# A change to a kernel

A Trainium2 kernel in raw Bass. Each change is traced through the code before it is run; then its result is given, and at the end why.

## The inputs

From the reference program:

~~~python
D_MODEL = 1024
BATCH = 1
SEQ = 512
DEPTH = 2
DEC_BATCH = 8
DEC_SEQ = 4
PAST_LEN = 2048
PAGE_SIZE = 128
HEAD_DIM = 64
EPS = 1e-6
ROPE_THETA = 10000.0
NEG_INF = -1e30
BIG = 1e9
FOX_HEADS = 8
FOX_WIDTH = FOX_HEADS * HEAD_DIM
FOX_QBLOCK = 128
FOX_GATE_BIAS = 4.0
POOL_WINDOWS = (2, 4, 8, 16)
POOL_GROUPS = len(POOL_WINDOWS)
POOL_WIDTH = D_MODEL - FOX_WIDTH
POOL_GROUP_CH = POOL_WIDTH // POOL_GROUPS
POOL_BUF = max(POOL_WINDOWS) - 1
AB_IN = 3 * FOX_WIDTH + FOX_HEADS + POOL_WIDTH
NSA_HEADS = D_MODEL // HEAD_DIM
NSA_KV_HEADS = 4
NSA_KV_WIDTH = NSA_KV_HEADS * HEAD_DIM
NSA_BRANCHES = 3
NSA_IN = NSA_HEADS * HEAD_DIM + 6 * NSA_KV_WIDTH + NSA_BRANCHES * NSA_HEADS
CMP_BLOCK = 32
CMP_STRIDE = 16
CMP_HIDDEN = 256
SEL_BLOCK = 64
SEL_TOPK = 16
WINDOW = 512
NSA_QBLOCK = 32
D_FF = ((8 * D_MODEL + 3 * 256 - 1) // (3 * 256)) * 256
N_AB = (DEPTH + 1) // 2
N_NSA = DEPTH // 2
kernel_name = 'fox_pool_nsa_adaln_decoder_step'
~~~

The reference program's inputs, by name, type and shape:

~~~text
x_prompt: float32 [1, 512, 1024]
x_sample: float32 [8, 4, 1024]
cache_fox_k: float32 [1, 160, 128, 8, 64]
cache_fox_v: float32 [1, 160, 128, 8, 64]
cache_fox_logf: float32 [1, 160, 128, 8]
state_pool: float32 [1, 8, 15, 512]
cache_nsa_kc: float32 [1, 160, 128, 4, 64]
cache_nsa_vc: float32 [1, 160, 128, 4, 64]
cache_nsa_ks: float32 [1, 160, 128, 4, 64]
cache_nsa_vs: float32 [1, 160, 128, 4, 64]
state_nsa_kw: float32 [1, 8, 512, 4, 64]
state_nsa_vw: float32 [1, 8, 512, 4, 64]
page_table: int32 [8, 16]
c_prompt: float32 [1, 1024]
c_sample: float32 [8, 1024]
w_mod: float32 [2, 1024, 6144]
b_mod: float32 [2, 6144]
norm_mix: float32 [2, 1024]
norm_ffn: float32 [2, 1024]
w_up: float32 [2, 1024, 5632]
w_down: float32 [2, 2816, 1024]
ab_w_in: float32 [1, 1024, 2056]
ab_b_fgate: float32 [1, 8]
ab_q_norm: float32 [1, 64]
ab_k_norm: float32 [1, 64]
ab_pool_map: float32 [1, 4, 128, 128]
ab_pool_scale: float32 [1, 512]
ab_w_out: float32 [1, 1024, 1024]
nsa_w_in: float32 [1, 1024, 2608]
nsa_b_gate: float32 [1, 48]
nsa_q_norm: float32 [1, 64]
nsa_k_norm: float32 [1, 3, 64]
nsa_cmp_pos_k: float32 [1, 32, 64]
nsa_cmp_w1_k: float32 [1, 2048, 256]
nsa_cmp_w2_k: float32 [1, 256, 64]
nsa_cmp_pos_v: float32 [1, 32, 64]
nsa_cmp_w1_v: float32 [1, 2048, 256]
nsa_cmp_w2_v: float32 [1, 256, 64]
nsa_w_out: float32 [1, 1024, 1024]
~~~

## The kernel

This version passes the check below. Parts that the changes do not touch are left out, as marked.

~~~python
from contextlib import ExitStack, contextmanager
import numpy as np
import concourse.bass as bass
from concourse import mybir
F32 = mybir.dt.float32
I32 = mybir.dt.int32
U32 = mybir.dt.uint32
F32R = mybir.dt.float32r
ALU = mybir.AluOpType
ACT = mybir.ActivationFunctionType
AX = mybir.AxisListType
ds = bass.ds
P = 128
D = 1024
KD = D // P
TP = 512
NB = 8
TS = 4
NS = NB * TS
NT = TP + NS
HALF = NT // 2
PT_TILES = TP // P
PAST = 2048
PAGE = 128
HD = 64
# ... lines 26 to 29 left out
FH = 8
DFF = 2816
KF = DFF // P
NSA_BR = 3
# ... lines 34 to 37 left out
NCMP_P = TP // STRIDE - 1
# ... lines 39 to 46 left out
FIRST = 94000
CONST = 6 * P + 2 * NT + 4 * RUN + PT_TILES * NCMP_P + 1 + NSEL + NS + 1
def meal_tile(tile):
    return tile[:, 0:512], tile[:, 512:].rearrange("p (s n) -> p s n", n=2048)
def take(engine, semaphore, value=1):
    engine.wait_ge(semaphore, value)
    engine.sem_clear(semaphore)
class Chain:
    def __init__(self, engine, semaphore):
        self.engine, self.semaphore = engine, semaphore
    def __call__(self, instruction):
        instruction.then_inc(self.semaphore, 1)
        self.engine.wait_ge(self.semaphore, 1)
        self.engine.sem_clear(self.semaphore)
class Kernel:
    def __init__(self, nc, ins, outs):
        self.nc, self.i, self.o = nc, ins, outs
        self.top = ExitStack()
        self.stages = 0
        self.ended = []
    @contextmanager
    def stage(self):
        nc = self.nc
        self.flush()
        self.stages += 1
        number = self.stages
        semaphores, made = ExitStack(), []
        with ExitStack() as held:
            def sb(name, shape, dt=F32):
                return held.enter_context(nc.sbuf_tensor(f"{name}_{number}", shape, dt))
            def sem(name):
                made.append(semaphores.enter_context(nc.semaphore(f"{name}_{number}")))
                return made[-1]
            yield sb, sem
        self.ended.append((semaphores, made))
    def flush(self):
        made = [s for _, m in self.ended for s in m]
# ... lines 84 to 97 left out
    def keep(self, name, shape, dt=F32):
        return self.top.enter_context(self.nc.sbuf_tensor(name, shape, dt))
    def setup(self, early_sem):
        nc, i = self.nc, self.i
        self.ps = self.top.enter_context(nc.psum_tensor("ps", [P, 8, 512], F32))
        ps = self.ps
# ... lines 104 to 108 left out
        self.ident, self.bd, self.rot, self.after, self.dmask = (part(P) for _ in range(5))
# ... lines 110 to 120 left out
        self.X = self.keep("X", [P, KD, NT])
        self.H = self.keep("H", [P, KD, NT])
# ... lines 123 to 127 left out
        self.root = self.beyond("Rfirst", [P, NT], EARLY - 4 * NT)[:, :]
# ... lines 129 to 131 left out
        X, VT, CT, CN = self.X, self.VT, self.CT, self.CN
        with self.stage() as (sb, sem):
# ... lines 134 to 137 left out
            silu, tr, xev, dc, vectors = sem("silu"), sem("tr"), sem("xev"), sem("dc"), sem("vectors")
            sums = {x: sem("x_" + x) for x in ("sq", "added")}
            root = dict(V=sb("V", [P, NT])[:, :], S=sb("S", [P, NT])[:, :], R=self.root, sem={x: sem("n_" + x) for x in ("ms", "v", "ln", "r")})
# ... lines 141 to 227 left out
    def beyond(self, name, shape, pad):
        with ExitStack() as held:
            if pad:
                held.enter_context(self.nc.sbuf_tensor(name + "_pad", [P, pad // 4], F32))
            return held.enter_context(self.nc.sbuf_tensor(name, shape, F32))
    def mod_work(self, name, sem, MR, W, rounds, banks):
        d = dict(rounds=rounds, banks=banks, slots=W.shape[1], W=W, MR=MR)
        d["full"] = [sem(f"{name}_full{n}") for n in range(d["slots"])]
        return d | {x: sem(f"{name}_{x}") for x in ("used", "rows", "turned", "added")}
# ... lines 237 to 266 left out
    def norm_tiles(self, sb, sem, l, which, spare, root=None):
        mod = self.mod
        if root is None:
            S, V, R = spare + [sb(x, [P, NT])[:, :] for x in ("S", "V", "R")[len(spare):]]
        else:
            S, V, R = None, None, root
        n = dict(V=V, R=R, S=S, A=sb("A", [P, KD, 9]), sem={x: sem("n_" + x) for x in self.NORM_SEMS})
        n["sh"] = mod[:, l, 24 * which:24 * which + 8, :]
        n["sc"] = mod[:, l, 24 * which + 8:24 * which + 16, :]
        n["gain"] = self.VT[:, 96 + 16 * which + 8 * l:96 + 16 * which + 8 * l + 8]
        return n
    SQUARES, SUM = 6, 7
    def square(self, act, n, k):
        if k >= 2:
            act.wait_ge(n["added"], k - 1)
        self.nc.scalar.activation(self.H[:, self.SQUARES if k else self.SUM, :], self.X[:, k, :], ACT.Square).then_inc(n["sq"], 1)
    def add_square(self, dve, link, n, k):
        dve.wait_ge(n["sq"], k + 1)
        link(self.nc.vector.tensor_tensor(self.H[:, self.SUM, :], self.H[:, self.SUM, :], self.H[:, self.SQUARES, :], ALU.add))
        dve.sem_inc(n["added"], 1)
    def root_act(self, act, n):
        nc, s = self.nc, n["sem"]
# ... lines 289 to 292 left out
    def root_pe(self, pe, n):
        for half in range(2):
            last = self.nc.tensor.matmul(self.ps[:, half, 0:HALF], self.ones, self.H[:, self.SUM, half * HALF:(half + 1) * HALF], start=True, stop=True)
        last.then_inc(n["sem"]["ms"], 1)
    def root_dve(self, dve, link, n, meanwhile):
        s, V = n["sem"], n["V"]
        dve.wait_ge(s["ms"], 1)
        link(self.nc.vector.tensor_scalar(V.rearrange("p (h n) -> p h n", h=2), self.ps[:, 0:2, 0:HALF], 1.0 / D, EPS, ALU.mult, ALU.add))
        dve.sem_inc(s["v"], 1)
# ... lines 302 to 308 stand in the diff
        act.wait_ge(s["decode"], 1)
        nc.scalar.copy(XH[:, :, TP:NT], H[:, :, TP:NT]).then_inc(s["x_high"], 1)
        for k in range(KD):
            act.wait_ge(s["h"], k + 1)
# ... lines 313 to 318 stand in the diff
    def norm_pe(self, pe, n, meal=None):
        for q in range(meal[1], meal[2]) if meal else ():
            self.mod_bite(pe, meal[0], q)
        if n["V"] is not None:
            self.root_pe(pe, n)
# ... lines 324 to 328 left out
    def norm_dve(self, dve, link, n, XH, XL, cut_first, meal=None):
        nc, ps, X, H, s = self.nc, self.ps, self.X, self.H, n["sem"]
# ... lines 331 to 343 left out
        def low(k):
            dve.wait_ge(s["x_high"], k + 2)
            nc.vector.scalar_tensor_tensor(XL[:, k, 0:TP], H[:, k, 0:TP], sh[:, k, 0:1], XH[:, k, 0:TP].bitcast(F32),
                                           ALU.add, ALU.subtract).then_inc(s["x_cut"], 1)
        for k in range(KD):
            nc.vector.scalar_tensor_tensor(H[:, k, 0:TP], X[:, k, 0:TP], A[:, k, 0:1], R[:, 0:TP], ALU.mult, ALU.mult).then_inc(s["h"], 1)
            if k == 0:
                dve.wait_ge(s["x_high"], 1)
                nc.vector.tensor_tensor(XL[:, :, TP:NT], H[:, :, TP:NT], XH[:, :, TP:NT].bitcast(F32), ALU.subtract).then_inc(s["x_cut"], 1)
# ... lines 353 to 357 left out
    def split(self, link, hi, lo, values):
        link(self.nc.vector.tensor_copy(hi, values))
        return self.nc.vector.tensor_tensor(lo, values, hi.bitcast(F32), ALU.subtract)
    def product(self, banks, w_hi, w_lo, x_hi, x_lo, first, last):
        for w, x, start, stop in ((w_hi, x_hi, first, False), (w_hi, x_lo, False, False), (w_lo, x_hi, False, last)):
# ... lines 363 to 369 stand in the diff
        raw_slots = 2 if K == KD else 1
# ... lines 371 to 377 stand in the diff
            free = [sem(f"w_free{s}") for s in range(raw_slots)]
            cut = [sem(f"w_cut{s}") for s in range(2)]
            used = [sem(f"w_used{s}") for s in range(2)]
            done = [sem(f"mm_done{m}") for m in range(2)]
            pfree = [sem(f"ps_free{m}") for m in range(2)]
            dc, x_high, x_cut, slices = sem("dc"), sem("x_high"), sem("x_cut"), sem("w_slices")
            GROUPS = [range(a, min(a + 4, KL)) for a in range(0, KL, 4)]
            if beside:
                beside.tiles(sb, sem, n_)
            sums = {x: sem("x_" + x) for x in ("new", "sq", "added")} if squares else None
            with nc.Block() as block:
                @block.sync
                def _(sp):
                    def load(j, part):
                        s = part % raw_slots
                        sp.dma_start(RAW[:, s, :, :], w[part * KL * P:(part + 1) * KL * P, ds(j * 256, 256)]
                                     .rearrange("(k p) n -> p k n", p=P)).then_inc(full[s], 16)
                    for s in range(raw_slots):
                        sp.sem_inc(free[s], 1)
# ... lines 397 to 419 left out
                            pe.wait_ge(n_["sem"]["x_cut"], k + 2)
# ... lines 421 to 463 left out
                def _(act):
# ... lines 465 to 468 left out
                    for k in range(0 if norm or made else K):
                        nc.scalar.copy(XH[:, k, :], x[:, k, :]).then_inc(x_high, 1)
                    for j in range(blocks):
                        for m in range(2 if residual is None else 0):
                            take(act, done[m])
                            if m == 1:
                                act.sem_inc(used[1], 1)
                            nc.scalar.copy(out[:, 2 * j + m, :].rearrange("p (h n) -> p h n", h=2),
                                           ps[:, 2 * m:2 * m + 2, 0:HALF]).then_inc(pfree[m], 1)
                        for m in range(2 if squares else 0):
                            act.wait_ge(sums["new"], 2 * j + m + 1)
                            self.square(act, sums, 2 * j + m)
                        if beside:
                            beside.scalar(act, j)
# ... lines 483 to 488 stand in the diff
                            dve.wait_ge(first[1], 16)
                        else:
                            take(dve, full[0], 16)
                        for ks in GROUPS:
# ... lines 493 to 498 stand in the diff
                        s = part % raw_slots
                        take(dve, full[s], 16)
                        take(dve, used[part])
                        link(self.split(link, WH[:, part, :, :], WL[:, part, :, :], RAW[:, s, :, :]))
                        dve.sem_inc(cut[part], 1)
                        dve.sem_inc(free[s], 1)
                    def add_block(c):
                        X, l, g = self.X, *residual
                        for m in range(2):
                            take(dve, done[m])
                            if m == 1:
                                dve.sem_inc(used[1], 1)
                            chunk = 2 * c + m
                            if squares and chunk >= 2:
                                self.add_square(dve, link, sums, chunk - 1)
                            gate = self.mod[:, l, ds(chunk + g, 1), 0:1].rearrange("p a b -> p (a b)")
                            gate_s = self.mod[:, l, ds(chunk + g, 1), 1:9].rearrange("p a b -> p (a b)")
                            for a, b, bank in ((0, HALF, 0), (HALF, TP, 1)):
                                xc = X[:, ds(chunk, 1), a:b].rearrange("p a n -> p (a n)")
                                nc.vector.scalar_tensor_tensor(xc, ps[:, 2 * m + bank, 0:b - a], gate, xc, ALU.mult, ALU.add)
                            link(nc.vector.tensor_tensor(tmp[:, :].rearrange("p (b t) -> p b t", b=NB),
                                                         ps[:, 2 * m + 1, TP - HALF:HALF].rearrange("p (b t) -> p b t", b=NB),
                                                         gate_s.unsqueeze(2).to_broadcast([P, NB, TS]), ALU.mult))
                            xs = X[:, ds(chunk, 1), TP:NT].rearrange("p a n -> p (a n)")
                            link(nc.vector.tensor_tensor(xs, xs, tmp[:, :], ALU.add))
                            dve.sem_inc(pfree[m], 1)
                            if squares:
# ... lines 526 to 531 stand in the diff
                            add_block(c)
                        if beside:
                            beside.vector(dve, link, c)
                    dve.sem_inc(used[1], 1)
                    if norm:
# ... lines 537 to 663 stand in the diff
            Y = sb("Y", [P, 5, D])
            tr, ev, st = sem("tr"), sem("ev"), sem("y_stored")
            with nc.Block() as block:
                @block.tensor
                def _(pe):
# ... lines 669 to 678 left out
                def _(dve):
                    for t in range(5):
                        w = P if t < 4 else NS
                        for half in range(2):
                            dve.wait_ge(tr, 2 * t + half + 1)
                            nc.vector.tensor_copy(Y[0:w, t, half * 512:(half + 1) * 512], ps[0:w, (2 * t + half) % 8, :]).then_inc(ev, 1)
# ... lines 685 to 688 left out
                        sp.dma_start(self.o["y_prompt"][0, t * P:(t + 1) * P, :], Y[:, t, :]).then_inc(st, 16)
                    sp.wait_ge(ev, 10)
                    sp.dma_start(self.o["y_sample"].rearrange("b t d -> (b t) d"), Y[0:NS, 4, :]).then_inc(st, 16)
                    sp.wait_ge(st, 80)
def newton(nc, link, r, v, t):
# ... lines 694 to 699 stand in the diff
        self.sums = PT[:, 9, :]
        self.XF, self.L, self.A, self.M = (PT[0:FH, n, :] for n in (10, 11, 12, 13))
        self.G = PT[:, 14:16, :].rearrange("p c n -> p (c n)")[:, 0:NB * PAGE].rearrange("p (b t) -> p b t", b=NB)
    def tiles(self, sb, sem, norm):
        self.norm = norm["sem"]
# ... lines 705 to 709 left out
    def load(self, sp):
        sp.dma_start(self.WF[:, :, :], self.k.i["ab_w_in"][:, 2048:2056].rearrange("(k p) n -> p k n", p=P)).then_inc(self.w_in, 16)
        sp.dma_start(self.FB[:, :], self.k.i["ab_b_fgate"].rearrange("o (h x) -> (o h) x", x=1)).then_inc(self.w_in, 16)
# ... lines 713 to 723 left out
        nc, ps, k_ = self.k.nc, self.k.ps, self.k
# ... lines 725 to 747 left out
        nc, ps = self.k.nc, self.k.ps
# ... lines 749 to 757 left out
    def vector(self, dve, link, j):
        nc, ps, k = self.k.nc, self.k.ps, self.k
        XF, A, L, M, NC, EP, G, TOT, LT = self.XF, self.A, self.L, self.M, self.NC, self.EP, self.G, self.TOT, self.LT
# ... lines 761 to 798 left out
class Gates:
    M = NSA_BR * 16
    def __init__(self, kernel, GT, GB):
        self.k, self.GT, self.GB = kernel, GT, GB
    def tiles(self, sb, sem, norm):
        self.norm = norm["sem"]
        self.WG, self.BG, self.G, self.DG = sb("WG", [P, KD, self.M]), sb("BG", [self.M, 1]), sb("G", [self.M, NT]), sb("DGt", [self.M, self.M, NS])
        self.w_in, self.nb, self.pre, self.ex, self.g, self.tr, self.mm = (sem("bg_" + n) for n in ("w_in", "nb", "pre", "ex", "g", "tr", "mm"))
    def load(self, sp):
        sp.dma_start(self.WG[:, :, :], self.k.i["nsa_w_in"][:, 2560:2560 + self.M].rearrange("(k p) n -> p k n", p=P)).then_inc(self.w_in, 16)
        sp.dma_start(self.BG[:, :], self.k.i["nsa_b_gate"].rearrange("o (h x) -> (o h) x", x=1)).then_inc(self.w_in, 16)
# ... lines 810 to 813 left out
    def tensor(self, pe, j):
        nc, ps, M = self.k.nc, self.k.ps, self.M
# ... lines 816 to 823 left out
        if j == 4:
# ... lines 825 to 829 left out
            flat = self.DG[:, :, :].rearrange("p c n -> p (c n)")
# ... lines 831 to 839 left out
    def vector(self, dve, link, j):
        nc, ps, M, G = self.k.nc, self.k.ps, self.M, self.G
# ... lines 842 to 851 left out
        if j == 5:
            dve.wait_ge(self.tr, 1)
            link(nc.vector.tensor_copy(self.GT[:, :, :], ps[:, 7, 0:PT_TILES * M].rearrange("p (t c) -> p t c", c=M)))
            first = self.GT[:, 0, :].rearrange("p (h r) -> p h r", r=NSA_BR)[:, :, 0]
# ... lines 856 to 858 left out
class Mixers(Kernel):
    def head_norm(self, PT, tiles, rope, loads=None, meal=None):
        nc, ps, CT = self.nc, self.ps, self.CT
# ... lines 862 to 866 left out
        with self.stage() as (sb, sem):
            SQ = sb("SQ", [P, RING, NT])
            V, R, T = sb("V", [P, NT]), sb("R", [P, NT]), sb("T", [P, NT])
            SUM, SPREAD, SAME = sb("SUM", [P, J, 32]), sb("SPREAD", [P, J, P]), sb("SAMEh", [P, 32])
            if rope:
                ROT, TA, TB = sb("ROT", [P, len(gains), P]), sb("TA", [P, 3, NT]), sb("TB", [P, 2, NT])
            made, sq, summed, v, ln, r, root, turned, b_done, rows, spread, scaled, added, dc = (sem("hn_" + n) for n in (
# ... lines 874 to 876 left out
            def halves(x):
                return x.rearrange("p (h n) -> p h n", h=2)
            with nc.Block() as block:
# ... lines 880 to 896 left out
                def _(pe):
                    def sums(j):
# ... lines 899 to 989 left out
    def to_tokens(self, PT, first, n, TOK, ring):
        nc, ps = self.nc, self.ps
        with self.stage() as (sb, sem):
# ... lines 993 to 998 left out
            def copy(engine, start):
                for u in range(start, len(units), 2):
                    t, q = units[u]
                    w = P if t < 4 else NS
                    engine.wait_ge(tr, u + 1)
                    dst, src = TOK[0:w, t, q * 512:(q + 1) * 512], ps[0:w, u % ring, :]
                    if start == 0:
                        nc.scalar.copy(dst, src).then_inc(ev[0], 1)
                    else:
                        nc.vector.tensor_copy(dst, src).then_inc(ev[1], 1)
# ... lines 1009 to 1024 left out
    def store_tokens(self, sp, TOK, stores, st):
        o, count = self.o, 0
        for name, c, width, row in stores:
            sp.dma_start(o[name + "_p"][0, 0].rearrange("(t p) h d -> p t (h d)", p=P), TOK[:, 0:4, c:c + width]).then_inc(st, 16)
            rows = o[name + "_s"][0].rearrange("b t h d -> b t (h d)")
# ... lines 1030 to 1037 left out
        nc, ps, i, o, H = self.nc, self.ps, self.i, self.o, self.H
# ... lines 1039 to 1135 left out
class PastAttention:
    R, PAGES, QUARTERS, SLOTS, BY_SP, FIRST = FH * TS, PAST // PAGE, 4, 7, 2, 5
    S, TURN, OUT, STATS = 4, 5, 6, 7
    SPREAD, SUM, NEW = 128, 129, 192
    def __init__(self, kernel, sb, sem, PT, TOK, NC, EP, first, stored, valued):
        R = self.R
        self.rows_free = ((stored, 64), (valued, 1))
        self.rows = TOK[:, 0:PT_TILES, :].rearrange("p t c -> p (t c)").rearrange("p (s a f) -> p s a f", s=2, a=self.QUARTERS)
        self.k, self.PT, self.NC, self.EP, self.first = kernel, PT, NC, EP, first
# ... lines 1145 to 1152 left out
        self.LEAST, self.ROW, self.W = sb("LEAST", [1, R]), sb("ROW", [1, P]), sb("W", [P, 3])
# ... lines 1154 to 1156 left out
        self.sp_full, self.pool_full = ([sem(f"fd_{n}_full{s}") for s in range(self.SLOTS)] for n in ("sp", "pool"))
        self.used, self.queries, self.scores, self.maxima, self.probs = (sem("fd_" + n) for n in ("used", "queries", "scores", "maxima", "probs"))
        self.turned, self.turned_out, self.new_turned, self.new_out, self.pv, self.o_out, self.o_turned, self.heads_out = (sem("fd_" + n) for n in (
            "turned", "turned_out", "new_turned", "new_out", "pv", "o_out", "o_turned", "heads_out"))
        self.m_turned, self.row_ready, self.row_exp, self.spread, self.weighed, self.summed, self.share_read, self.dc = (sem("fd_" + n) for n in (
            "m_turned", "row_ready", "row_exp", "spread", "weighed", "summed", "share_read", "dc"))
# ... lines 1163 to 1169 left out
    def load(self, engine, parity, k):
        kind, b, n = self.groups[k]
        if k >= self.SLOTS:
            engine.wait_ge(self.used, k - self.SLOTS + 1)
        elif k >= self.FIRST:
            for signal, value in self.rows_free:
                engine.wait_ge(signal, value)
        pages = self.k.i["cache_fox_k"] if kind == "k" else self.k.i["cache_fox_v"][0].rearrange("n t h d -> n t (h d)")
        for a in range(parity, self.QUARTERS, 2):
            at = b * self.PAGES + self.PER * a + n
            page = engine.value_load(self.k.pages[0:1, at:at + 1], min_val=0, max_val=self.k.n_pages - 1)
            engine.dma_start(self.slot(k)[:, a, :], pages[ds(page, 1), :, :].rearrange("a p f -> p (a f)")).then_inc(
                (self.pool_full if parity and k >= self.BY_SP else self.sp_full)[k % self.SLOTS], 16)
    def sp(self, sp, store):
        at = CONST + self.PAGES * self.R
# ... lines 1185 to 1211 left out
        nc, ps, R, PER, QUARTERS = self.k.nc, self.k.ps, self.R, self.PER, self.QUARTERS
        S, TURN, OUT, STATS = self.S, self.TURN, self.OUT, self.STATS
# ... lines 1214 to 1302 left out
        nc, ps = self.k.nc, self.k.ps
# ... lines 1304 to 1338 left out
        nc, ps, H, R = self.k.nc, self.k.ps, self.k.H, self.R
        QUARTERS, PT, QBA, SAME, NM, RS, SN, ROW, LEAST, W, O = self.QUARTERS, self.PT, self.QBA, self.SAME, self.NM, self.RS, self.SN, self.ROW, self.LEAST, self.W, self.O
        link = Chain(dve, self.dc)
# ... lines 1342 to 1415 left out
    def prompt_tiles(self, sb, sem, n_units, key_slots, fixed=None):
        T = dict(QS=sb("QS", [P, 4, TP], F32R), P3=sb("P3", [P, 4, TP]), PTB=sb("PTB", [P, 3, PT_TILES, P]),
                 NM=sb("NM", [P, n_units]), RC=sb("RC", [P, 2, PT_TILES]), O=sb("O", [P, 2, PT_TILES, P]), T=sb("T", [P, 2, PT_TILES, HD]),
                 PC=sb("PC", [P, 3, P]))
# ... lines 1420 to 1424 left out
    def prompt_attention(self, T, sems, groups, heads, keysets, outs, setup_dve, store, beside=None, values_act=None):
        nc, ps = self.nc, self.ps
# ... lines 1427 to 1439 left out
        place = {n: s for s, (kind, n) in enumerate(items) if kind == "unit"}
        out_place = {c: s for s, (kind, c) in enumerate(items) if kind == "out"}
        made = [sum(1 for kind, _ in items[:s] if kind) for s in range(len(items) + 1)]
# ... lines 1443 to 1453 left out
        for k, K in enumerate(keysets):
# ... lines 1455 to 1507 left out
                            pe.wait_ge(sems["added"], adds[done])
# ... lines 1509 to 1589 left out
                link = Chain(dve, sems["dc"])
# ... lines 1591 to 1629 left out
                            link(nc.vector.tensor_tensor(share, share, G["gate"], ALU.mult))
# ... lines 1631 to 1636 left out
                                dve.wait_ge(sems["added"], adds[g] - 2)
# ... lines 1638 to 1657 left out
                            pool.wait_ge(sems["added"], summed)
# ... lines 1659 to 1671 left out
                            pool.wait_ge(sems["added"], summed)
# ... lines 1673 to 1675 left out
                        nc.gpsimd.tensor_tensor(dst, dst, T2[:, adds[g] % 2, :, :], ALU.add).then_inc(sems["added"], 1)
# ... lines 1677 to 1681 left out
        nc, H = self.nc, self.H
# ... lines 1683 to 1733 left out
        keep = 512 - TS
# ... lines 1735 to 1742 left out
        nc, ps = self.nc, self.ps
# ... lines 1744 to 1836 left out
            dve.sem_inc(s["gh"], 1)
    def cmp_out(self, pe, s, c, v, n):
        nc, ps = self.nc, self.ps
# ... lines 1840 to 1854 left out
        nc, ps, n = self.nc, self.ps, TP // STRIDE
# ... lines 1856 to 1891 left out
        nc, H = self.nc, self.H
# ... lines 1893 to 1930 left out
        nc, ps, i = self.nc, self.ps, self.i
# ... lines 1932 to 1940 left out
        order = {job: n for n, job in enumerate(jobs)}
# ... lines 1942 to 1948 left out
        RAW = KS[:, :, :, :].rearrange("p s n f -> p s (n f)")
# ... lines 1950 to 2158 left out
        nc, ps, i, H = self.nc, self.ps, self.i, self.H
# ... lines 2160 to 2554 left out
    half = HD // 2
# ... lines 2556 to 2615 left out
~~~

## The check

Each version is built for the chip and then run in the instruction-level simulator with its race detector on. The run must end, and the outputs must be finite and agree with the reference within bounds. A version can fail by a data race, a semaphore race, a deadlock, NaN or inf, wrong values, a read of memory that it has not written, or a refusal by the build. The simulator fills memory that was never written with NaN and refuses most reads of bytes that still belong to an earlier tile. The race detector takes semaphore waits and drains, with what follows from them, as order. Queue order serves between TensorE's matmuls and transposes, except in the row-tile case below; on another engine it does not order a compute instruction's write after an earlier compute instruction's read, whatever the distance. It also counts as data races, when nothing orders them, two engines on one PSUM bank and 32-partition quadrant, reads included; two matmuls from different row tiles of one tiling mode into one bank and quadrant; and two Pool instructions in which different Q7 cores both read or both write the same 16 partitions, the cores being counted from each operand's start partition. A wait on an engine's compute instruction covers its earlier compute instructions. Most reads of SBUF or PSUM bytes last written under another tensor's name are refused, padding included.

## Change 1, to the kernel above

~~~diff
--- before.py
+++ after.py
@@ -302,7 +302,7 @@
         meanwhile()
         dve.wait_ge(s["r"], 1)
         newton(self.nc, link, n["R"], V, n["S"])
-    def norm_act(self, act, n, XH, keep, meal=None):
+    def norm_act(self, act, n, XH, keep, meal=None, between={}):
         nc, H, s = self.nc, self.H, n["sem"]
         if n["V"] is not None:
             self.root_act(act, n)
@@ -313,6 +313,8 @@
             nc.scalar.activation(XH[:, k, 0:TP], H[:, k, 0:TP], ACT.Identity, bias=n["sh"][:, k, 0:1]).then_inc(s["x_high"], 1)
             if meal and k == 1 and meal[3] == KD:
                 self.mod_rows(act, meal[0], meal[3] // KD - 1)
+            if k in between:
+                between[k]()
         for k in range(KD if keep else 0):
             act.wait_ge(s["x_cut"], k + 2)
             nc.scalar.activation(H[:, k, 0:TP], H[:, k, 0:TP], ACT.Identity, bias=n["sh"][:, k, 0:1]).then_inc(s["kept"], 1)
@@ -363,7 +365,7 @@
             for n in range(2):
                 mm = self.nc.tensor.matmul(self.ps[:, banks + n, 0:HALF], w, x[:, n * HALF:(n + 1) * HALF], start=start, stop=stop)
         return mm
-    def linear(self, name, w, K, blocks, x=None, out=None, residual=None, norm=None, first=None, meal=None, more=None, beside=None, squares=False, root=None):
+    def linear(self, name, w, K, blocks, x=None, out=None, residual=None, norm=None, first=None, meal=None, more=None, beside=None, squares=False, root=None, into=None):
         nc, ps = self.nc, self.ps
         KL = K // 2
         made = isinstance(x, tuple)
@@ -371,7 +373,8 @@
         with self.stage() as (sb, sem):
             RAW = sb("RAW" + name, [P, raw_slots, KL, 256])
             WH, WL = sb("WH" + name, [P, 2, KL, 256], F32R), sb("WL" + name, [P, 2, KL, 256], F32R)
-            XH, XL = x if made else (sb("XH" + name, [P, K, NT], F32R), sb("XL" + name, [P, K, NT], F32R))
+            XH = x[0] if made else sb("XH" + name, [P, K, NT], F32R)
+            XL = x[1] if made else sb("XL" + name, [P, K, NT], F32R) if into is None else into
             tmp = sb("tmp" + name, [P, NS])
             n_ = self.norm_tiles(sb, sem, *norm, [out[:, 2 * blocks - x, :] for x in (1, 2, 3)], root) if norm else None
             full = [sem(f"w_full{s}") for s in range(raw_slots)]
@@ -483,6 +486,10 @@
                 @block.vector
                 def _(dve):
                     link = Chain(dve, dc)
+                    def cut_x(ks):
+                        for k in ks:
+                            dve.wait_ge(x_high, k + 1)
+                            nc.vector.tensor_tensor(XL[:, k, :], x[:, k, :], XH[:, k, :].bitcast(F32), ALU.subtract).then_inc(x_cut, 1)
                     def cut_first():
                         raw = first[0] if first else RAW[:, 0, :, :]
                         if first:
@@ -493,6 +500,8 @@
                             k = slice(ks[0], ks[-1] + 1)
                             link(self.split(link, WH[:, 0, k, :], WL[:, 0, k, :], raw[:, k, :]))
                             dve.sem_inc(slices, 1)
+                            if into is not None:
+                                cut_x(ks)
                         if not first:
                             dve.sem_inc(free[0], 1)
                     def cut_weights(part):
@@ -526,6 +535,8 @@
                                 dve.sem_inc(sums["new"], 1)
                     def round_(c, more):
                         cut_weights(1)
+                        if into is not None and c == 0:
+                            cut_x(range(KL, K))
                         if more:
                             cut_weights(0)
                         if residual is not None:
@@ -537,127 +548,132 @@
                         self.norm_dve(dve, link, n_, XH, XL, cut_first, meal)
                     else:
                         cut_first()
-                    for k in range(0 if norm or made else K):
-                        dve.wait_ge(x_high, k + 1)
-                        nc.vector.tensor_tensor(XL[:, k, :], x[:, k, :], XH[:, k, :].bitcast(F32), ALU.subtract).then_inc(x_cut, 1)
+                    if not (norm or made) and into is None:
+                        cut_x(range(K))
                     for c in range(blocks):
                         round_(c, c + 1 < blocks)
                     if squares:
                         self.add_square(dve, link, sums, KD - 1)
     def swiglu(self, l, meal=None, more=None):
         nc, ps, H = self.nc, self.ps, self.H
-        up = self.i["w_up"][l].rearrange("(k p) (u n) -> p k u n", p=P, u=2)
+        up = self.i["w_up"][l].rearrange("(k p) (u n) -> p u k n", p=P, u=2)
         down = self.i["w_down"][l]
-        with self.stage() as (sb_a, sem_a):
-            GH, GL = sb_a("GH", [P, KF, NT], F32R), sb_a("GL", [P, KF, NT], F32R)
+        with self.stage() as (_, sem_a):
             DOWN = H[:, :, :].rearrange("p k n -> p (k n)")[:, 0:KF // 2 * 256].rearrange("p (k n) -> p k n", k=KF // 2)
             down_in = sem_a("down_in")
             with self.stage() as (sb, sem):
-                RAW, WH, WL = sb("RAWup", [P, 2, KD, P]), sb("WHup", [P, 2, KD, P], F32R), sb("WLup", [P, 2, KD, P], F32R)
+                G = sb("G", [P, KF, NT])
+                SG = sb("SG", [P, NT])[:, :]
+                n_ = self.norm_tiles(sb, sem, l, 1, [SG])
+                E, S = sb("Eup", [P, 3, HALF])[:, :, :], sb("Sup", [P, 4, 4 * P])[:, :, :]
+                TH, TL = sb("THup", [P, 3, 4, HALF], F32R)[:, :, :, :], sb("TLup", [P, 3, 4, HALF], F32R)[:, :, :, :]
+                WH, WL = sb("WHup", [P, 8, 4, P], F32R)[:, :, :, :], sb("WLup", [P, 8, 4, P], F32R)[:, :, :, :]
                 XH, XL = sb("XHup", [P, KD, NT], F32R), sb("XLup", [P, KD, NT], F32R)
-                SG = sb("SG", [P, NT])
-                n_ = self.norm_tiles(sb, sem, l, 1, [SG[:, :]])
-                full = [sem(f"up_w_full{u}") for u in range(2)]
-                free = [sem(f"up_w_free{u}") for u in range(2)]
-                cut = [sem(f"up_w_cut{u}") for u in range(2)]
-                w_used = sem("up_w_used")
-                gate_done = [sem(f"gate_done{s}") for s in range(2)]
-                up_done = [sem(f"up_done{s}") for s in range(2)]
-                silu_done, silu_used, dc = sem("silu_done"), sem("silu_used"), sem("dc")
-                used = [sem(f"pair_used{s}") for s in range(2)]
+                seven = Seven(self, sem, "up", WH, WL, S, E, XH, XL, TH, TL,
+                              [G[:, a:a + 4, :].rearrange("p c n -> p (c n)") for a in (KF - 4, KF - 8)])
+                silu, used = sem("up_silu"), seven.used
                 with nc.Block() as block:
                     @block.sync
                     def _(sp):
-                        def load(c, u):
-                            sp.dma_start(RAW[:, u, :, :], up[:, :, u, ds(c * P, P)]).then_inc(full[u], 16)
                         for u in range(2):
-                            load(0, u)
+                            seven.load(sp, u, up)
                         if more:
                             more(sp)
-                        with sp.Fori(1, KF) as c:
-                            for u in range(2):
-                                take(sp, free[u])
-                                load(c, u)
+                        for u in range(2, KF):
+                            seven.load(sp, u, up)
+                        sp.wait_ge(seven.cut, seven.read(KF - 1))
                         sp.dma_start(DOWN, down[0:KF // 2 * P, 0:256].rearrange("(k p) n -> p k n", p=P)).then_inc(down_in, 16)
                     @block.tensor
                     def _(pe):
-                        def chunk(s, u, k):
-                            return self.product(4 * s + 2 * u, WH[:, u, k, :], WL[:, u, k, :], XH[:, k, :], XL[:, k, :], k == 0, k == KD - 1)
-                        def pair(s):
-                            take(pe, used[s])
-                            for u, done in ((0, gate_done), (1, up_done)):
-                                take(pe, cut[u])
-                                for k in range(KD):
-                                    last = chunk(s, u, k)
-                                last.then_inc(done[s], 1)
                         self.norm_pe(pe, n_, meal)
-                        take(pe, used[0])
-                        for u in range(2):
-                            take(pe, cut[u])
+                        pe.wait_ge(seven.cut, 1)
                         for k in range(KD):
                             pe.wait_ge(n_["sem"]["x_cut"], k + 2)
-                            for u, done in ((0, gate_done), (1, up_done)):
-                                last = chunk(0, u, k)
-                                if k == KD - 1:
-                                    last.then_inc(done[0], 1)
+                            last = seven.eight(0, k)
                             if k == 3:
                                 self.norm_turn(pe, meal)
-                        pair(1)
-                        with pe.Fori(1, KF // 2) as j:
-                            for s in range(2):
-                                pair(s)
+                        last.then_inc(seven.done, 1)
+                        if meal:
+                            pe.wait_ge(meal[0]["added"], 1)
+                        pe.wait_ge(seven.cut, 2)
+                        for k in range(KD):
+                            last = seven.eight(1, k, (0,))
+                        last.then_inc(seven.done, 1)
+                        for k in range(KD):
+                            last = seven.eight(1, k, (1,))
+                        last.then_inc(seven.done, 1)
+                        for u in range(2, KF):
+                            seven.products(pe, u)
                     @block.scalar
                     def _(act):
-                        act.sem_inc(silu_used, 1)
-                        self.norm_act(act, n_, XH, False, meal)
-                        with act.Fori(0, KF // 2) as j:
-                            for s in range(2):
-                                take(act, gate_done[s])
-                                act.sem_inc(w_used, 1)
-                                take(act, silu_used)
-                                nc.scalar.activation(SG[:, :].rearrange("p (h n) -> p h n", h=2), ps[:, 4 * s:4 * s + 2, 0:HALF],
-                                                     ACT.Silu).then_inc(silu_done, 1)
+                        def gate(u):
+                            if u < 2:
+                                act.wait_ge(seven.done, 1 + u)
+                                if u == 1:
+                                    act.wait_ge(used, 1)
+                                nc.scalar.activation(SG.rearrange("p (h n) -> p h n", h=2), ps[:, 4 * u:4 * u + 2, 0:HALF], ACT.Silu).then_inc(silu, 1)
+                            else:
+                                act.wait_ge(seven.sums, 3 * (u - 1))
+                                nc.scalar.activation(SG, SG, ACT.Silu).then_inc(silu, 1)
+                        self.norm_act(act, n_, XH, True, meal, {2: lambda: seven.high_eight(act, 0), 5: lambda: seven.high_eight(act, 1)})
+                        gate(0)
+                        seven.high_sums_of_x(act, (0, 1))
+                        seven.high_first(act, 2)
+                        seven.high_mid(act, 2)
+                        seven.high_sums_of_x(act, (2, 3))
+                        gate(1)
+                        seven.high_end(act, 2)
+                        for u in range(2, KF):
+                            seven.high_last(act, u)
+                            seven.keep_first(act, u)
+                            if u + 1 < KF:
+                                seven.high_first(act, u + 1)
+                            seven.keep_rest(act, u)
+                            if u + 1 < KF:
+                                seven.high_mid(act, u + 1)
+                                seven.high_end(act, u + 1)
+                            gate(u)
                     @block.vector
                     def _(dve):
-                        link = Chain(dve, dc)
-                        def cut_weights(u):
-                            take(dve, full[u], 16)
-                            if u == 0:
-                                take(dve, w_used)
-                            link(self.split(link, WH[:, u, :, :], WL[:, u, :, :], RAW[:, u, :, :]))
-                            dve.sem_inc(cut[u], 1)
-                            dve.sem_inc(free[u], 1)
+                        link = Chain(dve, seven.dc)
                         def cut_first():
-                            for u in range(2):
-                                take(dve, full[u], 16)
-                                link(self.split(link, WH[:, u, :, :], WL[:, u, :, :], RAW[:, u, :, :]))
-                                dve.sem_inc(cut[u], 1)
-                                dve.sem_inc(free[u], 1)
-                        def pair(c, s):
-                            gh, gl = (g[:, ds(c, 1), :].rearrange("p a n -> p (a n)") for g in (GH, GL))
-                            take(dve, silu_done)
-                            halves = SG[:, :].rearrange("p (h n) -> p h n", h=2)
-                            link(nc.vector.tensor_tensor(halves, halves, ps[:, 4 * s + 2:4 * s + 4, 0:HALF], ALU.mult))
-                            dve.sem_inc(used[s], 1)
-                            link(self.split(link, gh, gl, SG[:, :]))
-                            dve.sem_inc(silu_used, 1)
-                        def round_(j, more):
-                            for s in range(2):
-                                if s == 0 or more:
-                                    cut_weights(0)
-                                take(dve, up_done[s])
-                                if s == 0 or more:
-                                    cut_weights(1)
-                                pair(2 * j + s, s)
-                        dve.sem_inc(used[0], 1)
+                            seven.cut_eight(dve, link)
+                        def up_times_gate(u):
+                            dve.wait_ge(silu, u + 1)
+                            if u < 2:
+                                dve.wait_ge(seven.done, 1 if u == 0 else 3)
+                                nc.vector.tensor_tensor(G[:, u, :].rearrange("p (h n) -> p h n", h=2), SG.rearrange("p (h n) -> p h n", h=2),
+                                                        ps[:, 4 * u + 2:4 * u + 4, 0:HALF], ALU.mult).then_inc(used, 1)
+                            else:
+                                dve.wait_ge(seven.done, seven.after(u, 6))
+                                nc.vector.tensor_tensor(G[:, u, HALF:NT], SG[:, HALF:NT], G[:, u, HALF:NT], ALU.mult)
+                                nc.vector.tensor_tensor(G[:, u, 0:HALF], SG[:, 0:HALF], ps[:, 4 * (u % 2), 0:HALF], ALU.mult).then_inc(used, 1)
                         self.norm_dve(dve, link, n_, XH, XL, cut_first, meal)
-                        if meal:
-                            dve.wait_ge(meal[0]["added"], 1)
-                        dve.sem_inc(used[1], 1)
-                        with dve.Fori(0, KF // 2 - 1) as j:
-                            round_(j, True)
-                        round_(KF // 2 - 1, False)
-            self.linear("dn", down, KF, 4, (GH, GL), residual=(l, 40), first=(DOWN, down_in), squares=(l == 0))
+                        seven.low_eight(dve)
+                        seven.sums_of_x(dve, link, n_["sem"]["kept"])
+                        up_times_gate(0)
+                        seven.low_sums_of_x(dve, (0, 1))
+                        seven.sums_of_w(dve, link, 2)
+                        seven.low_first(dve, 2)
+                        seven.low_mid(dve, 2)
+                        seven.low_sums_of_x(dve, (2, 3))
+                        seven.low_end(dve, 2)
+                        for u in range(2, KF):
+                            up_times_gate(u - 1)
+                            if u + 1 < KF:
+                                seven.sums_of_w(dve, link, u + 1)
+                            seven.low_last(dve, u)
+                            if u + 1 < KF:
+                                seven.low_first(dve, u + 1)
+                                seven.low_mid(dve, u + 1)
+                            seven.add_right(dve, u, SG[:, HALF:NT], G[:, u, HALF:NT])
+                            if u + 1 < KF:
+                                seven.low_end(dve, u + 1)
+                            seven.add_left(dve, u, SG[:, 0:HALF])
+                        up_times_gate(KF - 1)
+            with self.stage() as (sb, _):
+                GL = sb("GL", [P, KF, NT], F32R)
+                self.linear("dn", down, KF, 4, G, residual=(l, 40), first=(DOWN, down_in), squares=(l == 0), into=GL)
     def finish(self):
         nc, ps, X = self.nc, self.ps, self.X
         with self.stage() as (sb, sem):
@@ -694,6 +710,175 @@
     link(nc.vector.tensor_tensor(t, r, r, ALU.mult))
     link(nc.vector.scalar_tensor_tensor(t, t, -0.5, v, ALU.mult, ALU.mult))
     link(nc.vector.scalar_tensor_tensor(r, t, 1.5, r, ALU.add, ALU.mult))
+class Seven:
+    A11, A12, S1, A22, S2, S4, S3 = range(7)
+    PLACES = 4, 7, 5, 6
+    def __init__(self, kernel, sem, name, WH, WL, S, E, XH, XL, TH, TL, slots):
+        self.k, self.nc, self.ps = kernel, kernel.nc, kernel.ps
+        self.WH, self.WL, self.S, self.E, self.XH, self.XL, self.TH, self.TL = WH, WL, S, E, XH, XL, TH, TL
+        H = kernel.H[:, :, :].rearrange("p k n -> p (k n)")
+        self.slots = [x[:, 0:2048].rearrange("p (u k n) -> p u k n", u=2, k=KD) for x in slots + [H[:, 0:2048], H[:, 2048:4096]]]
+        self.full = [sem(f"{name}_w_full{s}") for s in range(2)]
+        self.high, self.cut, self.summed, self.done, self.kept, self.sums, self.used, self.x_sums, self.x_high, self.x_cut, self.dc = (
+            sem(f"{name}_{x}") for x in ("w_high", "w_cut", "w_summed", "done", "kept", "sums", "used", "x_sums", "x_sums_high", "x_sums_cut", "dc"))
+    def raw(self, u):
+        return self.slots[u % 2 + (2 if u >= 4 else 0)]
+    def after(self, u, i):
+        return 3 + 7 * (u - 2) + i + 1
+    def half(self, X, k, h):
+        return X[:, 4 * k:4 * k + 4, h * HALF:(h + 1) * HALF]
+    def load(self, sp, u, w):
+        if u in (4, 5):
+            sp.wait_ge(self.x_cut, 4)
+        elif u >= 2:
+            sp.wait_ge(self.cut, self.read(u - 2))
+        for a in range(2):
+            sp.dma_start(self.raw(u)[:, a, :, :], w[:, a, :, u * P:(u + 1) * P]).then_inc(self.full[u % 2], 16)
+    def read(self, u):
+        return u + 1 if u < 2 else 4 * u - 2
+    def raw_there(self, engine, u):
+        engine.wait_ge(self.full[u % 2], 32 * (u // 2 + 1))
+    def eight(self, u, k, rows=(0, 1)):
+        for a in rows:
+            place = 2 * a + k // 4 if u == 0 else self.PLACES[2 * a + k // 4]
+            last = self.k.product(4 * u + 2 * a, self.WH[:, place, k % 4, :], self.WL[:, place, k % 4, :], self.XH[:, k, :], self.XL[:, k, :],
+                                  k == 0, k == KD - 1)
+        return last
+    def operand(self, X, T, i):
+        return (self.half(X, 0, 0), T[:, 0], T[:, 1], self.half(X, 1, 1), T[:, 2], self.half(X, 1, 0), self.half(X, 0, 1))[i]
+    def products(self, pe, u):
+        bank = 4 * (u % 2)
+        order = ((self.A11, 0, True), (self.S1, 2, True), (self.S2, 0, False), (self.S4, 2, False), (self.S3, 0, False), (self.A12, 1, True), (self.A22, 0, False))
+        for i, (w, b, start) in enumerate(order):
+            if i == 0:
+                pe.wait_ge(self.used, u - 1)
+            if i in (0, 1, 3, 5):
+                pe.wait_ge(self.cut, 2 + 4 * (u - 2) + (1, 2, 0, 3, 0, 4)[i])
+            if i in (2, 3, 4):
+                pe.wait_ge(self.kept, 3 * (u - 2) + i - 1)
+            if i == 6:
+                pe.wait_ge(self.sums, 3 * (u - 2) + 2)
+            if u == 2 and i in (1, 2, 4, 6):
+                pe.wait_ge(self.x_cut, (0, 1, 2, 0, 3, 0, 4)[i])
+            xh, xl = self.operand(self.XH, self.TH, i), self.operand(self.XL, self.TL, i)
+            for k in range(4):
+                for n, (wt, x) in enumerate(((self.WH, xh), (self.WH, xl), (self.WL, xh))):
+                    last = self.nc.tensor.matmul(self.ps[:, bank + b, 0:HALF], wt[:, w, k, :], x[:, k, :], start=start and k == 0 and n == 0,
+                                                 stop=k == 3 and n == 2, skip_group_check=True)
+            last.then_inc(self.done, 1)
+    def eighth(self, W, a):
+        return (W[:, 4:8:3] if a == 0 else W[:, 5:7]).rearrange("p s k n -> p s (k n)")
+    def raw_parts(self, u, a):
+        return self.raw(u)[:, a].rearrange("p (s k) n -> p s (k n)", s=2)
+    def cut_eight(self, dve, link):
+        self.raw_there(dve, 0)
+        for a in range(2):
+            link(self.nc.vector.tensor_copy(self.WH[:, 2 * a:2 * a + 2].rearrange("p s k n -> p s (k n)"), self.raw_parts(0, a)))
+            link(self.nc.vector.tensor_tensor(self.WL[:, 2 * a:2 * a + 2].rearrange("p s k n -> p s (k n)"), self.raw_parts(0, a),
+                                              self.WH[:, 2 * a:2 * a + 2].rearrange("p s k n -> p s (k n)").bitcast(F32), ALU.subtract))
+        dve.sem_inc(self.cut, 1)
+    def high_eight(self, act, a):
+        if a == 0:
+            self.raw_there(act, 1)
+        self.nc.scalar.copy(self.eighth(self.WH, a), self.raw_parts(1, a)).then_inc(self.high, 1)
+    def low_eight(self, dve):
+        for a in range(2):
+            dve.wait_ge(self.high, a + 1)
+            last = self.nc.vector.tensor_tensor(self.eighth(self.WL, a), self.raw_parts(1, a), self.eighth(self.WH, a).bitcast(F32), ALU.subtract)
+        last.then_inc(self.cut, 1)
+    def x_sum(self, t):
+        return self.half(self.k.H, *((0, 0), (1, 1), (0, 1), (1, 0))[t])
+    def x_part(self, X, T, t):
+        return T[:, t] if t < 3 else self.half(X, 0, 1)
+    def sums_of_x(self, dve, link, kept):
+        t1, t2, t3, t4 = (self.x_sum(t) for t in range(4))
+        v = self.nc.vector
+        dve.wait_ge(kept, 4)
+        link(v.tensor_tensor(t1, t3, t1, ALU.subtract))
+        dve.sem_inc(self.x_sums, 1)
+        dve.wait_ge(kept, KD)
+        link(v.tensor_tensor(t3, t2, t3, ALU.subtract))
+        link(v.tensor_tensor(t2, t2, t1, ALU.subtract))
+        dve.sem_inc(self.x_sums, 1)
+        v.tensor_tensor(t4, t4, t2, ALU.subtract).then_inc(self.x_sums, 1)
+    def high_sums_of_x(self, act, which):
+        for t in which:
+            act.wait_ge(self.x_sums, (1, 2, 3, 3)[t])
+            if t == 3:
+                act.wait_ge(self.done, 3)
+            self.nc.scalar.copy(self.x_part(self.XH, self.TH, t), self.x_sum(t)).then_inc(self.x_high, 1)
+    def low_sums_of_x(self, dve, which):
+        for t in which:
+            dve.wait_ge(self.x_high, t + 1)
+            self.nc.vector.tensor_tensor(self.x_part(self.XL, self.TL, t), self.x_sum(t), self.x_part(self.XH, self.TH, t).bitcast(F32),
+                                         ALU.subtract).then_inc(self.x_cut, 1)
+    def block(self, u, a, k):
+        return self.raw(u)[:, a, 4 * k:4 * k + 4].rearrange("p k n -> p (k n)")
+    def sums_of_w(self, dve, link, u):
+        S, v = self.S, self.nc.vector
+        self.raw_there(dve, u)
+        if u > 2:
+            dve.wait_ge(self.cut, self.read(u - 1) - 1)
+        v.tensor_tensor(S[:, 3], self.block(u, 0, 0), self.block(u, 1, 0), ALU.subtract)
+        link(v.tensor_tensor(S[:, 0], self.block(u, 1, 0), self.block(u, 1, 1), ALU.add))
+        link(v.tensor_tensor(S[:, 1], S[:, 0], self.block(u, 0, 0), ALU.subtract))
+        v.tensor_tensor(S[:, 2], self.block(u, 0, 1), S[:, 1], ALU.subtract).then_inc(self.summed, 1)
+    def flat(self, W, at):
+        return W[:, at].rearrange("p s k n -> p s (k n)")
+    FIRST, MID, END, LAST = slice(0, 1), slice(2, 5, 2), slice(5, 7), slice(1, 4, 2)
+    def last_raw(self, u):
+        return self.raw(u)[:, :, 4:8].rearrange("p a k n -> p a (k n)")
+    def free_of(self, u, i):
+        return self.after(u - 1, i) if u > 2 else (1, None, 2, None, 3, None, 1)[i]
+    def high_first(self, act, u):
+        self.raw_there(act, u)
+        act.wait_ge(self.done, self.free_of(u, 0))
+        self.nc.scalar.copy(self.WH[:, self.A11].rearrange("p k n -> p (k n)"), self.block(u, 0, 0)).then_inc(self.high, 1)
+    def high_mid(self, act, u):
+        act.wait_ge(self.summed, u - 1)
+        act.wait_ge(self.done, self.free_of(u, 2))
+        self.nc.scalar.copy(self.flat(self.WH, self.MID), self.S[:, 0:2]).then_inc(self.high, 1)
+    def high_end(self, act, u):
+        act.wait_ge(self.done, self.free_of(u, 4))
+        self.nc.scalar.copy(self.flat(self.WH, self.END), self.S[:, 2:4]).then_inc(self.high, 1)
+    def high_last(self, act, u):
+        act.wait_ge(self.done, self.free_of(u, 6))
+        self.nc.scalar.copy(self.flat(self.WH, self.LAST), self.last_raw(u)).then_inc(self.high, 1)
+    def low_first(self, dve, u):
+        dve.wait_ge(self.high, 2 + 4 * (u - 2) + 1)
+        self.nc.vector.tensor_tensor(self.WL[:, self.A11].rearrange("p k n -> p (k n)"), self.block(u, 0, 0),
+                                     self.WH[:, self.A11].rearrange("p k n -> p (k n)").bitcast(F32), ALU.subtract).then_inc(self.cut, 1)
+    def low_mid(self, dve, u):
+        dve.wait_ge(self.high, 2 + 4 * (u - 2) + 2)
+        self.nc.vector.tensor_tensor(self.flat(self.WL, self.MID), self.S[:, 0:2], self.flat(self.WH, self.MID).bitcast(F32), ALU.subtract).then_inc(self.cut, 1)
+    def low_end(self, dve, u):
+        dve.wait_ge(self.high, 2 + 4 * (u - 2) + 3)
+        self.nc.vector.tensor_tensor(self.flat(self.WL, self.END), self.S[:, 2:4], self.flat(self.WH, self.END).bitcast(F32), ALU.subtract).then_inc(self.cut, 1)
+    def low_last(self, dve, u):
+        dve.wait_ge(self.high, 2 + 4 * (u - 2) + 4)
+        self.nc.vector.tensor_tensor(self.flat(self.WL, self.LAST), self.last_raw(u), self.flat(self.WH, self.LAST).bitcast(F32), ALU.subtract).then_inc(self.cut, 1)
+    def bank(self, u, b):
+        return self.ps[:, 4 * (u % 2) + b, 0:HALF]
+    def keep_first(self, act, u):
+        act.wait_ge(self.done, self.after(u, 0))
+        if u > 2:
+            act.wait_ge(self.sums, 3 * (u - 2))
+        self.nc.scalar.copy(self.E[:, 0], self.bank(u, 0)).then_inc(self.kept, 1)
+    def keep_rest(self, act, u):
+        act.wait_ge(self.done, self.after(u, 1))
+        self.nc.scalar.copy(self.E[:, 1], self.bank(u, 2)).then_inc(self.kept, 1)
+        act.wait_ge(self.done, self.after(u, 2))
+        self.nc.scalar.copy(self.E[:, 2], self.bank(u, 0)).then_inc(self.kept, 1)
+    def add_right(self, dve, u, upper, lower):
+        dve.wait_ge(self.kept, 3 * (u - 2) + 3)
+        dve.wait_ge(self.done, self.after(u, 3))
+        dve.wait_ge(self.used, u)
+        self.nc.vector.tensor_tensor(upper, self.E[:, 2], self.bank(u, 2), ALU.add).then_inc(self.sums, 1)
+        dve.wait_ge(self.done, self.after(u, 4))
+        self.nc.vector.tensor_tensor(lower, self.E[:, 1], self.bank(u, 0), ALU.add).then_inc(self.sums, 1)
+    def add_left(self, dve, u, upper):
+        dve.wait_ge(self.done, self.after(u, 5))
+        self.nc.vector.tensor_tensor(upper, self.E[:, 0], self.bank(u, 1), ALU.add).then_inc(self.sums, 1)
 class Forget:
     def __init__(self, kernel, PT, NC, EP):
         self.k, self.PT, self.NC, self.EP = kernel, PT, NC, EP
~~~

### Trace

1. The diff, in order.
- `norm_act` gains `between`, callbacks after chunk k of `XH`.
- `linear` gains `into`: `XL` becomes the given tensor, and `cut_x` runs per weight group.
- `swiglu` drops `GH`/`GL`. A stage holds `G`, `SG`, `E`, `S`, `TH`, `TL`, `WH`, `WL`, `XH`, `XL`, and a later one holds `GL`.
- SP loads 22 chunks by `seven.load`; PE, ACT and DVE follow `Seven`.
- `Seven` (new) has seven half-size products per chunk, banks 4*(u%2)+{0,1,2}, semaphores `full[2]`, `high`, `cut`, `summed`, `done`, `kept`, `sums`, `used`, `x_sums`, `x_high`, `x_cut`, `dc`.

2. Algebra. `sums_of_w` gives S1=A21+A22, S2=S1-A11, S4=A12-S2, S3=A11-A21. `sums_of_x` gives T1=B12-B11, T3=B22-B12, T2=B22-T1, and B21-T2. Bank 0 collects P1, then +S2T2 (U2), +S3T3 (U3), +A22(B21-T2), which is C21. Bank 2 holds S1T1, then +S4B22. `E0`=P1, `E1`=S1T1, `E2`=U2. Upper right is E2+bank 2=C12, lower right is E1+bank 0=C22, upper left is E0+bank 1=C11. The slices FIRST 0, MID 2,4, END 5,6, LAST 1,3 match the index constants. The values are right.

3. Bank order for a chunk u>=2. Could PE write bank 0 while ACT copies it? i=2 waits `kept` 3(u-2)+1, i=3 waits +2, i=4 waits +3, and i=6 waits `sums` 3(u-2)+2, after the lower sum read bank 0. Chunk u starts after `used` u-1, which is `up_times_gate(u-2)` on the same bank group. Only i=0, 1 and 5 start a bank, each a different one, so no `first_mm` hits another open group (the Trainium skill's PSUM page: the zero region is one bank). Closed.

4. `done` and weights. `done` is 1 after chunk 0, 2 and 3 after chunk 1, then `after(u,i)=3+7(u-2)+i+1`. For u=2 the places freed are 0 at done 1, 2 and 4 at done 2, 5 and 6 at done 3, 1 and 3 at done 1, matching `PLACES` 4,7,5,6. For u=3, `high_mid` waits after(2,2)=6, the S2 product. `cut` goes 1, 2, then four per chunk in the order first, mid, end, last; PE waits 3, 4, 5, 6 for u=2. ACT issues `high` in that same order. Closed.

5. `S` reuse. `sums_of_w(u)` waits `read(u-1)-1`=4u-7; for u=3 that is 5, which is `low_end(2)`, itself after `high_end(2)`. Closed. `SG`: `add_right(u)` waits `used` u; `gate(u)` waits all three sums; `E[:,0]` is rewritten after `sums` 3(u-2). Closed.

6. `XH` half (0,1) is rewritten by sum t=3. ACT waits `done` 3, when both full chunks have read it; `low_sums_of_x` follows `x_high` 4. PE waits `x_cut` 1..4 for u=2. Closed.

7. H as weight slots. `sums_of_x` waits `kept` 4 and 8, and each `kept` follows `x_cut` of `norm_dve`, so the old readers are finished. `load(4)` and `load(5)` write H after `x_cut` 4, when all four sums have been read by both engines. As bytes, ordered. DOWN waits `cut` 82 = read(21); the last raw reads are done.

8. `full` counts, by hand. Chunk u posts 2 x 16 on `full[u%2]`, and `raw_there` waits 32*(u//2+1). load(2): waits `cut` 1, after raw_there(0). load(3): waits `cut` 2, after ACT's raw_there(1). load(4): waits only `x_cut` 4. Have load(2)'s DMAs landed by then? `x_cut` 4 comes from `low_sums_of_x(dve,(2,3))`, which DVE issues after `sums_of_w(2)` with `full[0]`>=64. Yes, and ACT's `high_first(2)` also precedes its `x_high` 4.

9. load(5), on `full[1]`. The code is `if u in (4, 5): sp.wait_ge(self.x_cut, 4)`, so it is issued straight after load(4). Is load(3), which also counts on `full[1]`, known to have landed? The first waits for chunk 3 are `raw_there(3)` in `sums_of_w(3)` and `high_first(3)`, both inside the u=2 trip. DVE enters that trip only after `low_sums_of_x(dve,(2,3))` and `low_end(2)`; ACT enters after `high_sums_of_x(act,(2,3))`. What does `x_cut` 4 depend on? `x_high` 4, `x_sums` 3, `done` 3 (chunks 0 and 1), `sums_of_w(2)`, `low_first(2)`, `low_mid(2)`: raw chunks 0, 1 and 2 only. Nothing touches chunk 3.

10. Consequence. At `wait_ge(full[1], 64)` the value is 32 from chunk 1, and both load(3)'s 32 and load(5)'s 32 may be in flight. The wait for chunk 3 can be met partly by increments of load(5). The Trainium skill's DMA page states that two in-flight DMAs sharing one semaphore let such a wait pass before the first has landed, and that completion is not FIFO per issuing engine. So one wait can be met by different increments, and the order of load(5)'s increments against it is open, on every schedule.

11. Do later loads share the fault? load(6) waits `cut` 14 = low_last(4), after every raw_there(4); load(7) waits 18, after raw_there(5). Those are ordered. Only chunk 5 lacks it.

12. `G` and `GL`. `G` is released, and `GL`, first in the next stage, may take its bytes. `cut_x` reads `x[:,k,:]` under `G`, last written as `G`, and writes the same bytes as `GL`; PE then reads `GL`. Each read keeps its writer's name. Raw chunks sit in G rows 14 to 21 and are overwritten only after chunk 3 is consumed. The per-chunk PE waits of `linear` are left out.

13. Space. The new stage is 159840 bytes (G 47872, W 32768, X 34816, T 26112, S 8192, E 3264, SG, V and R 6528, A 288) against 161952 before. Smaller.

14. Deadlock. ACT `gate(0)` needs done 1; DVE `up_times_gate(0)` needs silu 1; then the sums flow. In trip u=2, PE i=5 needs low_last(2), issued before `add_left`. No cycle appears.

15. Weighing. Algebra, banks, weight slots and space hold. The unordered reuse of `full[1]` by chunks 3 and 5 is present whatever the timing, since no wait links them. The forecast is a semaphore race, with a data race on chunk 3's raw slot as its companion.

Verdict before the run: it fails with a semaphore race (chance of passing: 13 in 100).

### Result

The version failed with a semaphore race.

~~~text
SemaphoreRace: SP (I-9402) increments semaphore 174:up_w_full1_13 from 64 to 80 and is not ordered after Activation (I-11642)'s wait for it >= 64, which can be met by SP (I-9396) (incremented it to 48), SP (I-9397) (incremented it to 64) and also by SP (I-9397) (incremented it to 64) and this update: on hardware the wait may pass after either.
~~~

## Trying a fix

Steps 8 to 10 found it. I-9396 and I-9397 are load(3), taking up_w_full1_13 to 48 and 64; I-9402 is load(5), to 80; I-11642 waits for 64 in raw_there(3). SP must see load(3) landed before load(5).

~~~diff
--- before.py
+++ after.py
@@ -731,4 +731,5 @@
         if u in (4, 5):
             sp.wait_ge(self.x_cut, 4)
+            self.raw_there(sp, u - 2)
         elif u >= 2:
             sp.wait_ge(self.cut, self.read(u - 2))
~~~

SP now waits for full[1] at 64 before load(5). Only loads 1 and 3 have been issued on it, so 64 means both landed, and load(5) follows every increment that the chunk 3 waits count. load(4) gets the same wait on full[0], already satisfied. No count or space changes, and load(3) needs only cut 2, so no cycle arises. The remaining risk is a second fault hidden in the new schedule, the handover from G to GL or the left-out waits of linear. Chance of passing: 82 in 100.

The patched version passed the check.

The run confirms that the added wait ends the reported race and that the handover from `G` to `GL` passes; it was not run on a chip. The patch cures the fault. It gives up the overlap of load(5) with load(3). The added wait is not the only one that serves: holding load(5) until both engines have passed their chunk 3 waits, as `cut` 10 = read(3) shows, would also do, in the same branch of `load`; those waits, too, pass only once load(3) has landed.

## Why change 1 failed

The message names an increment that is not ordered after a wait it can help meet. The whole rule is this: an increment that the wait did not count, but that can help meet it, races when it is ordered neither after that wait nor after the increments that the wait counted.

Before the change, `take(sp, free[u])` protected these lines: DVE raised `free[u]` only after its `take(dve, full[u], 16)`.

A chip could be harmed: its DMA engines finish independently, so ACT or DVE could read stale parts of chunk 3 (not run).

The trace in hindsight. The forecast was right. Step 9 decided it, by listing what `x_cut` 4 depends on and finding no use of chunk 3; step 10 gave the count of 64 that the message repeats. Both hold.

Recounted and holding: read(21) = 82, after(2,2) = 6, `cut` 5 for `sums_of_w(3)`, and 159840 against 161952 bytes.

Step 12 left `linear`'s per-chunk PE waits to left-out lines. The patched version keeps the rest of the change, so the doubts over banks, weight slots, space and deadlock are settled for the simulator only. The companion that step 15 names, chunk 3 read before it lands, was not reported; the patched version does not have it, since load(5) there waits for `full[1]` at 64, which loads 1 and 3 alone have to supply.

To carry over. When several DMA loads count on one semaphore and one load's gate is swapped for another event, check that the new load follows either every wait for the previous load on that semaphore or the previous load's own increments, and not only that the destination bytes are free.
